# A change to a kernel

A Trainium2 kernel in Tile. Each change is traced through the code before it is run; then its result is given, and at the end why.

## The inputs

From the reference program:

~~~python
D_MODEL = 1024
BATCH = 1
SEQ = 512
DEPTH = 1
D_MIX = D_MODEL
D_A = D_MIX // 2
D_B = D_MIX - D_A
HEAD_DIM = 64
H_A = D_A // HEAD_DIM
H_B = D_B // HEAD_DIM
N_KV = 2
GQA = H_B // N_KV
D_KV = N_KV * HEAD_DIM
CHUNK = 128
CMP_BLOCK = 32
CMP_STRIDE = 16
CMP_HIDDEN = 256
SEL_BLOCK = 64
N_SELECT = 16
WINDOW = 512
Q_BLOCK = 128
N_GATES = 3
D_IN = 2 * D_A + D_B + 6 * D_KV + N_GATES * H_B
D_FF = int(math.ceil(8 * D_MODEL / 3 / 256)) * 256
EPS = 1e-6
NEG = -1e30
FORCE = 1e4
kernel_name = "hybrid_gmlp_nsa_parallel_heads"
_first_inputs = setup_inputs
_narrow_inputs = setup_inputs
~~~

The reference program's inputs, by name, type and shape:

~~~text
x: float32 [1, 512, 1024]
norm_mix_w: float32 [1, 1024]
w_in: float32 [1, 1024, 2328]
gmlp_norm_w: float32 [1, 512]
gmlp_ws: float32 [1, 8, 128, 128]
gmlp_bs: float32 [1, 8, 128]
cmp_pos_k: float32 [1, 32, 64]
cmp_pos_v: float32 [1, 32, 64]
cmp_k_w1: float32 [1, 2048, 256]
cmp_k_w2: float32 [1, 256, 64]
cmp_v_w1: float32 [1, 2048, 256]
cmp_v_w2: float32 [1, 256, 64]
gate_b: float32 [1, 24]
out_norm_a_w: float32 [1, 512]
out_norm_b_w: float32 [1, 512]
w_o: float32 [1, 1024, 1024]
norm_ffn_w: float32 [1, 1024]
w_gate: float32 [1, 1024, 2816]
w_up: float32 [1, 1024, 2816]
w_down: float32 [1, 2816, 1024]
final_norm_w: float32 [1024]
~~~

## The kernel

This version passes the check below. Lines that stand in the diff are not repeated here, as marked.

~~~python
from contextlib import ExitStack
import concourse.bass as bass
import concourse.tile as tile
from concourse import mybir
from concourse.masks import make_identity
from concourse._compat import with_exitstack
F32 = mybir.dt.float32
F32R = mybir.dt.float32r
AF = mybir.ActivationFunctionType
OP = mybir.AluOpType
AX = mybir.AxisListType
PSUM = bass.MemoryType.PSUM
EPS = 1e-6
NEG = -8e30
BIG = 3e38
P = 128
S = 512
NT = S // P
DM = 1024
KD = DM // P
DA = 512
HD = 64
NH = 8
NKV = 2
NCMP = 31
DFF = 2816
NFB = DFF // P
# ... lines 28 to 33 stand in the diff
    tc: tile.TileContext,
    x, norm_mix_w, w_in, gmlp_norm_w, gmlp_ws, gmlp_bs,
    cmp_pos_k, cmp_pos_v, cmp_k_w1, cmp_k_w2, cmp_v_w1, cmp_v_w2,
    gate_b, out_norm_a_w, out_norm_b_w, w_o, norm_ffn_w,
    w_gate, w_up, w_down, final_norm_w,
    out,
):
    nc = tc.nc
# ... lines 42 to 57 stand in the diff
        nc.vector.tensor_tensor(out=o, in0=a, in1=hi.bitcast(F32), op=OP.subtract)
    def copy_a(o, a):
# ... lines 60 to 77 stand in the diff
        nc.tensor.matmul(ps, lhsT=sl, rhs=mh, start=False, stop=last)
    def bcast_row(vec, n, name, tag=None):
# ... lines 80 to 98 stand in the diff
    nc.vector.memset(ones, 1.0)
    mhalf = cp.tile([P, 1], F32, name="mhalf")
    nc.vector.memset(mhalf, -0.5)
    maskw = cp.tile([P, S], F32, name="maskw")
    nc.gpsimd.memset(maskw, 0.0)
    nc.gpsimd.affine_select(out=maskw[:, S - P:], in_=maskw[:, S - P:], compare_op=OP.is_ge, fill=NEG,
                            base=0, pattern=[[-1, P]], channel_multiplier=1)
    cmask = cp.tile([P, NT, 32], F32, name="cmask")
    nc.gpsimd.memset(cmask, 0.0)
    nc.gpsimd.affine_select(out=cmask, in_=cmask, compare_op=OP.is_ge, fill=NEG,
                            base=-31, pattern=[[P, NT], [-16, 32]], channel_multiplier=1)
    valid = cp.tile([P, 1], F32, name="valid")
    nc.gpsimd.memset(valid, 1.0)
    nc.gpsimd.affine_select(out=valid, in_=valid, compare_op=OP.is_ge, fill=0.0,
                            base=-31, pattern=[[0, 1]], channel_multiplier=1)
# ... lines 114 to 169 stand in the diff
            for par in range(2):
                base = z[rows, par:par + 1]
# ... lines 172 to 230 stand in the diff
                nc.tensor.matmul(kc, lhsT=w2_sb[:, c], rhs=hid[:, c].rearrange("p (h n) -> p h n", h=NKV),
                                 start=(c == 0), stop=(c == 1))
            for par in range(2):
                A = KC[:, :, par, par * HD:par * HD + NCMP]
                B = KC[:, :, par, par * HD + 32:par * HD + 32 + NCMP]
                copy_a(A[0:HD], kc)
                copy_a(B[HD:P], kc)
                sub(A[HD:P], kc, A[0:HD])
                sub(B[0:HD], kc, A[0:HD])
        else:
            vc = cps[:NCMP, :, 0:HD]
            for h in range(NKV):
                for c in range(2):
                    nc.tensor.matmul(vc[:, h], lhsT=hid[:, c, h * NCMP:(h + 1) * NCMP], rhs=w2_sb[:, c],
# ... lines 245 to 250 stand in the diff
    nc.gpsimd.memset(gw.bitcast(F32), 0.0)
# ... lines 252 to 358 stand in the diff
        nc.vector.tensor_reduce(out=mx, in_=s, op=OP.max, axis=AX.X)
        nc.vector.tensor_tensor(out=s, in0=s, in1=mx.unsqueeze(2).to_broadcast([P, NH, 32]), op=OP.subtract)
        nc.scalar.activation(s, s, AF.Exp, scale=0.125)
        sm = small([P, NH], f"smc{i}", "smc")
        nc.vector.tensor_reduce(out=sm, in_=s, op=OP.add, axis=AX.X)
        nc.vector.reciprocal(sm, sm)
        if i == 0:
# ... lines 366 to 414 stand in the diff
                PT = t4([P, 2, S], F32R, f"PT_{name}")
                copy_a(PT[:rows, 0], ptf)
# ... lines 417 to 532 stand in the diff
        "gate_b", "out_norm_a_w", "out_norm_b_w", "w_o", "norm_ffn_w",
        "w_gate", "w_up", "w_down", "final_norm_w"]
_OUTS = [((1, 512, 1024), "float32")]
def kernel(**inputs):
    import numpy as _np
    import concourse.bacc as _bacc
    import concourse.tile as _tile
    from concourse import mybir as _mybir
    from concourse.bass_utils import run_bass_kernel_spmd as _run
    nc = _bacc.Bacc("TRN2", target_bir_lowering=False, num_devices=1)
    arrays, args = {}, []
    for name in _INS:
        a = _np.ascontiguousarray(inputs[name])
        arrays[f"in_{name}_dram"] = a
        args.append(nc.dram_tensor(f"in_{name}_dram", a.shape, _mybir.dt.from_np(a.dtype), kind="ExternalInput").ap())
    for i, (shape, dtype) in enumerate(_OUTS):
        dt = _mybir.dt.from_np(_np.dtype(dtype))
        args.append(nc.dram_tensor(f"out_{i}_dram", shape, dt, kind="ExternalOutput").ap())
    with _tile.TileContext(nc) as tc:
        hybrid_gmlp_nsa_kernel(tc, *args)
    r = _run(nc, [arrays], core_ids=[0])
    return r.results[0]["out_0_dram"]
~~~

## The check

Each version is built for the chip and then run in the instruction-level simulator with its race detector on. The run must end, and the outputs must be finite and agree with the reference within bounds. A version can fail by a data race, a semaphore race, a deadlock, NaN or inf, wrong values, a read of memory that it has not written, or a refusal by the build. The simulator fills memory that was never written with NaN and refuses most reads of bytes that still belong to an earlier tile. Tile gives a tile its slot at its first write; tiles of one tag take their slots in the order in which the code first writes them, while other ready work may be reordered; a deadlock over slots is found when the kernel is built. The race detector takes semaphore waits and drains, with what follows from them, as order. Queue order serves between TensorE's matmuls and transposes, except in the row-tile case below; on another engine it does not order a compute instruction's write after an earlier compute instruction's read, whatever the distance. It also counts as data races, when nothing orders them, two engines on one PSUM bank and 32-partition quadrant, reads included; two matmuls from different row tiles of one tiling mode into one bank and quadrant; and two Pool instructions in which different Q7 cores both read or both write the same 16 partitions, the cores being counted from each operand's start partition. A wait on an engine's compute instruction covers its earlier compute instructions. Most reads of SBUF or PSUM bytes last written under another tensor's name are refused, padding included.

## Change 1, to the kernel above

~~~diff
--- before.py
+++ after.py
@@ -28,6 +28,7 @@
 C_U, C_V, C_Q, C_KC, C_KS, C_KW, C_G = 0, 512, 1024, 1536, 1792, 2048, 2304
 NG = 24
 FFN_GROUPS = (12, 10)
+NBIG, NP, NRAW, NSPL, T4, T2 = 11, 3, 3, 4, 3, 5
 @with_exitstack
 def hybrid_gmlp_nsa_kernel(
     ctx: ExitStack,
@@ -42,16 +43,16 @@
     x, out = x[0], out[0]
     w_in, w_o, w_gate, w_up, w_down = w_in[0], w_o[0], w_gate[0], w_up[0], w_down[0]
     cp = ctx.enter_context(tc.tile_pool(name="consts", bufs=1))
-    bp = ctx.enter_context(tc.tile_pool(name="big", bufs=7))
+    bp = ctx.enter_context(tc.tile_pool(name="big", bufs=NBIG))
     wp = ctx.enter_context(tc.tile_pool(name="weights", bufs=2))
     tp = ctx.enter_context(tc.tile_pool(name="temps", bufs=3))
     sp = ctx.enter_context(tc.tile_pool(name="small", bufs=4))
-    def big(shape, dt, name):
-        return bp.tile(shape, dt, tag="big", name=name)
+    def b8(shape, dt, name):
+        return bp.tile(shape, dt, tag="b8", name=name)
     def t4(shape, dt, name):
-        return tp.tile(shape, dt, tag="t4", name=name, bufs=3)
+        return tp.tile(shape, dt, tag="t4", name=name, bufs=T4)
     def t2(shape, dt, name):
-        return tp.tile(shape, dt, tag="t2", name=name, bufs=4)
+        return tp.tile(shape, dt, tag="t2", name=name, bufs=T2)
     def small(shape, name, tag, bufs=4):
         return sp.tile(shape, F32, name=name, tag=tag, bufs=bufs)
     def sub(o, a, hi):
@@ -60,18 +61,21 @@
         nc.scalar.activation(o, a, AF.Copy)
     def scale_p(o, a, s):
         nc.gpsimd.tensor_scalar(out=o, in0=a, scalar1=s, scalar2=1.0, op0=OP.mult, op1=OP.mult)
-    def load_unit(parts, shape, name):
-        raw = wp.tile([P, *shape], F32, tag="wr", name=f"{name}_r")
-        for dst, src in parts:
-            nc.sync.dma_start(dst(raw), src)
-        hi = wp.tile([P, *shape], F32R, tag="wh", name=f"{name}_h")
-        lo = wp.tile([P, *shape], F32R, tag="wl", name=f"{name}_l")
-        copy_a(hi, raw)
-        sub(lo, raw, hi)
-        return hi, lo
+    def load_raw(src, shape, name):
+        raw = wp.tile([P, *shape], F32, tag="wr", name=f"{name}_r", bufs=NRAW)
+        nc.sync.dma_start(raw, src)
+        return raw
+    def split(raw, shape, name):
+        w = wp.tile([P, 2, *shape], F32R, tag="ws", name=f"{name}_s", bufs=NSPL)
+        copy_a(w[:, 0], raw)
+        sub(w[:, 1], raw, w[:, 0])
+        return w[:, 0], w[:, 1]
     def load_cols(w, r0, nk, c0, n, name):
         src = w[r0:r0 + nk * P, c0:c0 + n].rearrange("(k p) f -> p k f", p=P)
-        return load_unit([(lambda r: r, src)], [nk, n], name)
+        return split(load_raw(src, [nk, n], name), [nk, n], name)
+    def after(later, earlier):
+        tc.add_manual_dep(later.ins, earlier.ins.name,
+                          mybir.DependencyInfo(mybir.DependencyClass.NoSync, mybir.DependencyReason.DATA), reason="order")
     def mm3(ps, sh, sl, mh, ml, first, last):
         nc.tensor.matmul(ps, lhsT=sh, rhs=mh, start=first, stop=False)
         nc.tensor.matmul(ps, lhsT=sh, rhs=ml, start=False, stop=False)
@@ -80,19 +84,24 @@
         t = cp.tile([P, DM if tag else n], F32, name=name, tag=tag or name)[:, :n]
         nc.sync.dma_start(t, bass.AP(tensor=vec.tensor, offset=vec.offset, ap=[[0, P], [1, n]]))
         return t
-    x_sb = big([P, NT, DM], F32, "x_sb")
-    for t in range(NT):
-        nc.sync.dma_start(x_sb[:, t], x[t * P:(t + 1) * P])
+    x_sb = [b8([P, 2, DM], F32, f"x_sb{t}") for t in range(2)]
+    def xt(t):
+        return x_sb[t // 2][:, t % 2]
     wrow = t4([1, DM], F32, "wrow")
     nc.scalar.dma_start(wrow, norm_mix_w)
-    u_kcvc = load_cols(w_in, 0, KD, C_KC, 256, "w_kcvc")
+    wv_raw = []
+    for t in range(NT):
+        nc.sync.dma_start(xt(t), x[t * P:(t + 1) * P])
+        if t < NRAW:
+            wv_raw.append(load_raw(w_in[t * 256:(t + 1) * 256, C_V:C_V + 512].rearrange("(k p) f -> p k f", p=P),
+                                   [2, 512], f"wv{t}"))
     vec = cp.tile([80, P], F32, name="vec")
-    nc.scalar.dma_start(vec[0:4], out_norm_a_w[0].rearrange("(k p) -> k p", p=P))
-    nc.scalar.dma_start(vec[4:8], out_norm_b_w[0].rearrange("(k p) -> k p", p=P))
-    nc.scalar.dma_start(vec[8:16], gmlp_bs[0])
+    nc.gpsimd.dma_start(vec[0:4], out_norm_a_w[0].rearrange("(k p) -> k p", p=P))
+    nc.gpsimd.dma_start(vec[4:8], out_norm_b_w[0].rearrange("(k p) -> k p", p=P))
+    nc.gpsimd.dma_start(vec[8:16], gmlp_bs[0])
     for r0, pos in ((16, cmp_pos_k), (48, cmp_pos_v)):
         for c in range(2):
-            nc.scalar.dma_start(vec[r0:r0 + 32, c * HD:(c + 1) * HD], pos[0])
+            nc.gpsimd.dma_start(vec[r0:r0 + 32, c * HD:(c + 1) * HD], pos[0])
     ident = cp.tile([P, P], F32, name="ident")
     make_identity(nc, ident)
     ones = cp.tile([1, P], F32, name="ones")
@@ -114,56 +123,86 @@
     def rstd_of(ssq, n, name):
         ms = small([P, 1], f"ms_{name}", "ms", 8)
         nc.vector.tensor_scalar(out=ms, in0=ssq, scalar1=1.0 / n, scalar2=EPS, op0=OP.mult, op1=OP.add)
-        r = sp.tile([P, 1], F32, name=f"rstd_{name}", tag="rstd", bufs=8)
+        r = small([P, 1], f"rstd_{name}", "rstd", 8)
         nc.gpsimd.tensor_tensor(out=r, in0=ms, in1=mhalf, op=OP.pow)
         return r
     def square_sum(src, junk, name):
-        acc = sp.tile([P, 1], F32, name=f"ssq_{name}", tag="ssq", bufs=8)
+        acc = small([P, 1], f"ssq_{name}", "ssq", 8)
         nc.scalar.activation(junk, src, AF.Square, accum_out=acc)
         return acc
-    def norm_transpose(pool, tag, bufs, x_t, ssq, wb, dst_h, dst_l, t, name):
+    def norm_transpose(x_t, ssq, wb, xs, dst_h, dst_l, t, name):
         r = rstd_of(ssq, DM, name)
-        xs = t4([P, DM], F32, f"xs_{name}")
         for hf in range(2):
             c = slice(hf * 512, hf * 512 + 512)
-            nc.vector.scalar_tensor_tensor(out=xs[:, c], in0=x_t[:, c], scalar=r, in1=wb[hf],
+            nc.vector.scalar_tensor_tensor(out=xs[:, c], in0=x_t[:, c], scalar=r, in1=wb[:, c],
                                            op0=OP.mult, op1=OP.mult)
-            pt = pool.tile([P, 4, P], F32, tag=tag, name=f"pt_{name}_{hf}", bufs=bufs)
+            pt = bank("T", [P, 4, P], f"pt_{name}_{hf}")
             for k in range(4):
                 nc.tensor.transpose(pt[:, k], xs[:, (hf * 4 + k) * P:(hf * 4 + k + 1) * P], ident)
-            d = (slice(None), slice(hf * 4, hf * 4 + 4), slice(t * P, (t + 1) * P))
-            copy_a(dst_h[d], pt)
-            sub(dst_l[d], pt, dst_h[d])
+            d = (slice(None), slice(None), slice(t * P, (t + 1) * P))
+            copy_a(dst_h[hf][d], pt)
+            sub(dst_l[hf][d], pt, dst_h[hf][d])
     zp = tc.tile_pool(name="ps_z", bufs=1, space=PSUM, reuse_waits="tile")
     ps = zp.__enter__()
-    def bank(tag, bufs, shape, name):
-        return ps.tile(shape, F32, tag=tag, name=name, bufs=bufs)
-    wps = [bank("M", 5, [P, 512], f"wps{h}") for h in range(2)]
+    NB = {"M": 2, "S": 2, "T": 3, "O": 1, "G": 4, "D": 4}
+    def bank(tag, shape, name):
+        return ps.tile(shape, F32, tag=tag, name=name, bufs=NB[tag])
+    wbn = cp.tile([P, DM], F32, name="wbn", tag="wb")
     for h in range(2):
-        nc.tensor.matmul(wps[h], lhsT=ones, rhs=wrow[:, h * 512:h * 512 + 512], start=True, stop=True)
-    hT_h = big([P, KD, S], F32R, "hT_h")
-    hT_l = big([P, KD, S], F32R, "hT_l")
-    for t in range(NT):
-        junk = t4([P, DM], F32, f"junk{t}")
-        ssq = square_sum(x_sb[:, t], junk, f"x{t}")
-        norm_transpose(ps, "T", 3, x_sb[:, t], ssq, wps, hT_h, hT_l, t, f"x{t}")
-    vps = bank("T", 3, [P, 512], "vps")
+        wps = bank("S", [P, 512], f"wps{h}")
+        nc.tensor.matmul(wps, lhsT=ones, rhs=wrow[:, h * 512:h * 512 + 512], start=True, stop=True)
+        copy_a(wbn[:, h * 512:h * 512 + 512], wps)
+    hTh = [b8([P, 4, S], F32R, f"hTh{a}") for a in range(2)]
+    hTl = [b8([P, 4, S], F32R, f"hTl{a}") for a in range(2)]
+    for t in range(NT):
+        xs = t4([P, DM], F32, f"xs{t}")
+        ssq = square_sum(xt(t), xs, f"x{t}")
+        norm_transpose(xt(t), ssq, wbn, xs, hTh, hTl, t, f"x{t}")
+    def tokmajor(c0, name, tags, raws=()):
+        zs = [bank(tags[t], [P, 512], f"z_{name}{t}") for t in range(NT)]
+        units = []
+        for g in range(4):
+            if g < len(raws):
+                units.append(split(raws[g], [2, 512], f"w{name}{g}"))
+            else:
+                units.append(load_cols(w_in, g * 256, 2, c0, 512, f"w{name}{g}"))
+        for t in range(NT):
+            ts = slice(t * P, (t + 1) * P)
+            for g, (hi, lo) in enumerate(units):
+                for k in range(2):
+                    kk = g * 2 + k
+                    mm3(zs[t], hTh[kk // 4][:, kk % 4, ts], hTl[kk // 4][:, kk % 4, ts], hi[:, k], lo[:, k],
+                        kk == 0, kk == KD - 1)
+        return zs
+    vnh = b8([P, NT, DA], F32R, "vnh")
+    vnl = b8([P, NT, DA], F32R, "vnl")
+    zs = tokmajor(C_V, "v", "MMSS", wv_raw)
+    gwb = bcast_row(gmlp_norm_w, DA, "gwb", tag="wb2")
+    for t, z in enumerate(zs):
+        gv = t2([P, DA], F32, f"gv{t}")
+        nc.scalar.activation(gv, z, AF.Gelu_apprx_tanh)
+        vf = t2([P, DA], F32, f"vf{t}")
+        ssq = square_sum(gv, vf, f"v{t}")
+        r = rstd_of(ssq, DA, f"v{t}")
+        nc.vector.scalar_tensor_tensor(out=vf, in0=gv, scalar=r, in1=gwb, op0=OP.mult, op1=OP.mult)
+        copy_a(vnh[:, t], vf)
+        sub(vnl[:, t], vf, vnh[:, t])
+    vps = bank("T", [P, 512], "vps")
     nc.tensor.transpose(vps[:, :80], vec, ident[:80, :80])
     vecT = cp.tile([P, 80], F32, name="vecT")
     copy_a(vecT, vps[:, :80])
     w_a, w_b, bsT = vecT[:, 0:4], vecT[:, 4:8], vecT[:, 8:16]
     pos = {"k": vecT[:, 16:48], "v": vecT[:, 48:80]}
-    def fblock(unit, c0, name):
-        hi, lo = unit
-        z = bank("M", 5, [P, S], f"z_{name}")
+    def fblock(c0, name):
+        hi, lo = load_cols(w_in, 0, KD, c0, P, f"w_{name}")
+        z = bank("M", [P, S], f"z_{name}")
         for k in range(KD):
-            mm3(z, hi[:, k, c0:c0 + P], lo[:, k, c0:c0 + P], hT_h[:, k], hT_l[:, k], k == 0, k == KD - 1)
+            mm3(z, hi[:, k], lo[:, k], hTh[k // 4][:, k % 4], hTl[k // 4][:, k % 4], k == 0, k == KD - 1)
         return z
     NX = NKV * NCMP
-    X2b = big([P, 2, 16, 2, NX], F32R, "X2")
     X2 = {}
-    for kv_i, nm in enumerate(("k", "v")):
-        z = fblock(u_kcvc, kv_i * P, f"c{nm}")
+    def blocks(nm, c0):
+        z = fblock(c0, f"c{nm}")
         xf = t4([P, 16, NKV, NCMP], F32, f"xf_{nm}")
         for h in range(NKV):
             rows = slice(h * HD, (h + 1) * HD)
@@ -172,59 +211,43 @@
                 src = bass.AP(tensor=base.tensor, offset=base.offset, ap=[base.ap[0], [2, 16], [16, NCMP]])
                 pv = pos[nm][rows, par::2].unsqueeze(2).to_broadcast([HD, 16, NCMP])
                 nc.vector.tensor_tensor(out=xf[par * HD:(par + 1) * HD, :, h, :], in0=src, in1=pv, op=OP.add)
-        X2[nm] = X2b[:, kv_i]
+        X2[nm] = b8([P, 16, 2, NX], F32R, f"X2_{nm}")
         xff = xf.rearrange("p c h n -> p c (h n)")
         copy_a(X2[nm][:, :, 0, :], xff)
         sub(X2[nm][:, :, 1, :], xff, X2[nm][:, :, 0, :])
-    KAB = big([P, NKV, 2, 2, S], F32R, "KAB")
-    Vt = cp.tile([P, 2, NT, NKV, P], F32R, name="Vt")
-    QS = big([P, NH, S], F32R, "QS")
-    def keys(br, z):
-        for kv in range(NKV):
-            rows = slice(kv * HD, (kv + 1) * HD)
-            A, B = KAB[:, kv, 0, br], KAB[:, kv, 1, br]
-            copy_a(A[0:HD], z[rows])
-            copy_a(B[HD:P], z[rows])
-            hi = A[0:HD] if kv == 0 else B[HD:P]
-            sub(A[HD:P], z[rows], hi)
-            sub(B[0:HD], z[rows], hi)
-    def values(br, z):
-        vT = t2([P, S], F32, f"vT{br}")
-        copy_a(vT, z)
-        pt = bank("T", 3, [P, NT * NKV, HD], f"ptv{br}")
-        for j in range(NT):
-            nc.tensor.transpose(pt[:, 2 * j:2 * j + 2, :], vT[:, j * P:(j + 1) * P], ident)
-        v = Vt[:, br].rearrange("p j k c -> p (j k) c")
-        copy_a(v[:, :, 0:HD], pt)
-        sub(v[:, :, HD:P], pt, v[:, :, 0:HD])
-    for br, c0 in ((0, C_KS), (1, C_KW)):
-        u = load_cols(w_in, 0, KD, c0, 256, f"w_kv{br}")
-        keys(br, fblock(u, 0, f"k{br}"))
-        values(br, fblock(u, P, f"v{br}"))
     sel = cp.tile([2 * NX, NX], F32, name="sel")
     nc.vector.tensor_tensor(out=sel, in0=ident[:2 * NX, 0:NX], in1=ident[:2 * NX, NX:2 * NX], op=OP.add)
     KC = cp.tile([P, NKV, 2, P], F32R, name="KC")
     VC = cp.tile([32, NKV, P], F32R, name="VC")
     nc.gpsimd.memset(KC.bitcast(F32), 0.0)
     nc.gpsimd.memset(VC.bitcast(F32), 0.0)
-    for nm, w1, w2 in (("k", cmp_k_w1, cmp_k_w2), ("v", cmp_v_w1, cmp_v_w2)):
-        w2_sb = cp.tile([P, 2, HD], F32, name=f"w2_{nm}")
-        nc.sync.dma_start(w2_sb, w2[0].rearrange("(k p) d -> p k d", p=P))
-        pre = bank("M", 5, [P, 512], f"pre_{nm}")
-        for g in range(2):
-            hi, lo = load_cols(w1[0], g * 1024, 8, 0, 256, f"w1{nm}{g}")
-            for c in range(8):
-                lhs = X2[nm][:, g * 8 + c].rearrange("p a n -> p (a n)")
-                nc.tensor.matmul(pre[:2 * NX, :256], lhsT=lhs, rhs=hi[:, c], start=(g == 0 and c == 0), stop=False)
-                nc.tensor.matmul(pre[:2 * NX, :256], lhsT=lhs, rhs=lo[:, c], start=False, stop=(g == 1 and c == 7))
+    W1 = {"k": cmp_k_w1, "v": cmp_v_w1}
+    W2 = {"k": cmp_k_w2, "v": cmp_v_w2}
+    PRE, W2S = {}, {}
+    def compress_part(nm, g):
+        if g == 0:
+            PRE[nm] = bank("O", [P, 512], f"pre_{nm}")
+            W2S[nm] = cp.tile([P, 2, HD], F32, name=f"w2_{nm}")
+            nc.sync.dma_start(W2S[nm], W2[nm][0].rearrange("(k p) d -> p k d", p=P))
+        raw = load_raw(W1[nm][0, g * 512:(g + 1) * 512].rearrange("(c p) f -> p c f", p=P), [4, 256], f"w1{nm}{g}")
+        w = wp.tile([P, 4, 2, 256], F32R, tag="ws", name=f"w1{nm}{g}_s", bufs=NSPL)
+        copy_a(w[:, :, 0], raw)
+        sub(w[:, :, 1], raw, w[:, :, 0])
+        for c in range(4):
+            cc = g * 4 + c
+            nc.tensor.matmul(PRE[nm][:2 * NX], lhsT=X2[nm][:, cc].rearrange("p a n -> p (a n)"),
+                             rhs=w[:, c].rearrange("p a f -> p (a f)"), start=(cc == 0), stop=(cc == 15))
+    def compress_end(nm):
+        pre, w2_sb = PRE[nm], W2S[nm]
         pre_sb = t2([P, 256], F32, f"pre_sb_{nm}")
         copy_a(pre_sb[:2 * NX], pre[:2 * NX, :256])
-        hps = bank("M", 5, [P, 2, NX], f"hps_{nm}")
+        nc.vector.tensor_tensor(out=pre_sb[:2 * NX], in0=pre[:2 * NX, 256:], in1=pre_sb[:2 * NX], op=OP.add)
+        hps = bank("T", [P, 2, NX], f"hps_{nm}")
         for c in range(2):
             nc.tensor.matmul(hps[:, c], lhsT=pre_sb[:2 * NX, c * P:(c + 1) * P], rhs=sel, start=True, stop=True)
         hid = t2([P, 2, NX], F32, f"hid_{nm}")
         nc.scalar.activation(hid, hps, AF.Gelu_apprx_tanh)
-        cps = bank("M", 5, [P, NKV, NCMP + 33], f"cps_{nm}")
+        cps = bank("T", [P, NKV, NCMP + 33], f"cps_{nm}")
         if nm == "k":
             kc = cps[:HD, :, 0:NCMP]
             for c in range(2):
@@ -245,6 +268,47 @@
                                      start=(c == 0), stop=(c == 1))
             copy_a(VC[:NCMP, :, 0:HD], vc)
             sub(VC[:NCMP, :, HD:P], vc, VC[:NCMP, :, 0:HD])
+    KAB = [b8([P, 2, 2, S], F32R, f"KAB{kv}") for kv in range(NKV)]
+    Vt = b8([P, 2, NT, NKV, P], F32R, "Vt")
+    QS = [b8([P, 4, S], F32R, f"QS{kv}") for kv in range(NKV)]
+    def keys(br, z):
+        for kv in range(NKV):
+            rows = slice(kv * HD, (kv + 1) * HD)
+            A, B = KAB[kv][:, 0, br], KAB[kv][:, 1, br]
+            copy_a(A[0:HD], z[rows])
+            copy_a(B[HD:P], z[rows])
+            hi = A[0:HD] if kv == 0 else B[HD:P]
+            sub(A[HD:P], z[rows], hi)
+            sub(B[0:HD], z[rows], hi)
+    def values(br, z):
+        vT = t2([P, S], F32, f"vT{br}")
+        copy_a(vT, z)
+        pt = bank("T", [P, NT * NKV, HD], f"ptv{br}")
+        for j in range(NT):
+            nc.tensor.transpose(pt[:, 2 * j:2 * j + 2, :], vT[:, j * P:(j + 1) * P], ident)
+        v = Vt[:, br].rearrange("p j k c -> p (j k) c")
+        copy_a(v[:, :, 0:HD], pt)
+        sub(v[:, :, HD:P], pt, v[:, :, 0:HD])
+    def queries(b):
+        z = fblock(C_Q + b * P, f"q{b}")
+        Q, e = QS[b // 2], 2 * (b % 2)
+        copy_a(Q[0:HD, e], z[0:HD])
+        copy_a(Q[HD:P, e + 1], z[HD:P])
+        sub(Q[HD:P, e], z[0:HD], Q[0:HD, e])
+        sub(Q[0:HD, e + 1], z[HD:P], Q[HD:P, e + 1])
+    blocks("k", C_KC)
+    blocks("v", C_KC + P)
+    work = [lambda: keys(0, fblock(C_KS, "k0")), lambda: values(0, fblock(C_KS + P, "v0")),
+            lambda: queries(0), lambda: queries(1), lambda: queries(2), lambda: queries(3),
+            lambda: keys(1, fblock(C_KW, "k1")), lambda: values(1, fblock(C_KW + P, "v1"))]
+    for g in range(4):
+        work[g]()
+        compress_part("k", g)
+    compress_end("k")
+    for g in range(4):
+        work[4 + g]()
+        compress_part("v", g)
+    compress_end("v")
     g_raw = t2([P, KD, NG], F32, "g_raw")
     nc.sync.dma_start(g_raw, w_in[:, C_G:C_G + NG].rearrange("(k p) f -> p k f", p=P))
     gw = t4([P, KD, P], F32R, "gw")
@@ -252,107 +316,39 @@
     copy_a(gw[:, :, 0:NG], g_raw)
     sub(gw[:, :, 32:32 + NG], g_raw, gw[:, :, 0:NG])
     gb = bcast_row(gate_b, NG, "gb")
-    zg = bank("M", 5, [P, S], "zg")
+    zg = bank("M", [P, S], "zg")
     for k in range(KD):
-        nc.tensor.matmul(zg, lhsT=gw[:, k], rhs=hT_h[:, k], start=(k == 0), stop=False)
-        nc.tensor.matmul(zg, lhsT=gw[:, k], rhs=hT_l[:, k], start=False, stop=(k == KD - 1))
+        nc.tensor.matmul(zg, lhsT=gw[:, k], rhs=hTh[k // 4][:, k % 4], start=(k == 0), stop=False)
+        nc.tensor.matmul(zg, lhsT=gw[:, k], rhs=hTl[k // 4][:, k % 4], start=False, stop=(k == KD - 1))
     gT = t2([64, S], F32, "gT")
     copy_a(gT, zg[:64])
-    ptg = bank("T", 3, [P, NT, 64], "ptg")
+    ptg = bank("T", [P, NT, 64], "ptg")
     for t in range(NT):
         nc.tensor.transpose(ptg[:, t], gT[:, t * P:(t + 1) * P], ident[:64, :64])
     gates = cp.tile([P, NT, NG], F32, name="gates")
     gs = cp.tile([P, NT, NG], F32, name="gs")
     nc.vector.tensor_tensor(out=gs, in0=ptg[:, :, 0:NG], in1=gb.unsqueeze(1).to_broadcast([P, NT, NG]), op=OP.add)
     nc.vector.tensor_tensor(out=gs, in0=ptg[:, :, 32:32 + NG], in1=gs, op=OP.add)
-    for qu in range(2):
-        u = load_cols(w_in, 0, KD, C_Q + qu * 256, 256, f"w_q{qu}")
-        for b in range(2):
-            z = fblock(u, b * P, f"q{qu}{b}")
-            e = qu * 4 + b * 2
-            copy_a(QS[0:HD, e], z[0:HD])
-            copy_a(QS[HD:P, e + 1], z[HD:P])
-            sub(QS[HD:P, e], z[0:HD], QS[0:HD, e])
-            sub(QS[0:HD, e + 1], z[HD:P], QS[HD:P, e + 1])
-    ws = t4([P, NH, P], F32, "ws")
-    nc.sync.dma_start(ws, gmlp_ws[0].rearrange("h t s -> t h s"))
-    nc.gpsimd.affine_select(out=ws, in_=ws, compare_op=OP.is_ge, fill=0.0, base=0,
-                            pattern=[[0, NH], [-1, P]], channel_multiplier=1)
-    wsT = big([P, 2, NH, P], F32R, "wsT")
-    ua = big([P, NT, DA], F32, "ua")
-    for hf in range(2):
-        pt = bank("T", 3, [P, 4, P], f"ptws{hf}")
-        for k in range(4):
-            nc.tensor.transpose(pt[:, k], ws[:, hf * 4 + k], ident)
-        copy_a(wsT[:, 0, hf * 4:hf * 4 + 4], pt)
-        sub(wsT[:, 1, hf * 4:hf * 4 + 4], pt, wsT[:, 0, hf * 4:hf * 4 + 4])
-    gwb = bcast_row(gmlp_norm_w, DA, "gwb", tag="wb")
-    def tokmajor(c0, name):
-        zs = [bank("M", 5, [P, 512], f"z_{name}{t}") for t in range(NT)]
-        for g in range(2):
-            hi, lo = load_cols(w_in, g * 512, 4, c0, 512, f"w_{name}{g}")
-            for t in range(NT):
-                ts = slice(t * P, (t + 1) * P)
-                for k in range(4):
-                    kk = g * 4 + k
-                    mm3(zs[t], hT_h[:, kk, ts], hT_l[:, kk, ts], hi[:, k], lo[:, k], kk == 0, kk == KD - 1)
-        return zs
-    vn = big([P, 2, NT, DA], F32R, "vn")
-    for t, z in enumerate(tokmajor(C_V, "v")):
-        gv = t2([P, DA], F32, f"gv{t}")
-        nc.scalar.activation(gv, z, AF.Gelu_apprx_tanh)
-        vf = t2([P, DA], F32, f"vf{t}")
-        ssq = square_sum(gv, vf, f"v{t}")
-        r = rstd_of(ssq, DA, f"v{t}")
-        nc.vector.scalar_tensor_tensor(out=vf, in0=gv, scalar=r, in1=gwb, op0=OP.mult, op1=OP.mult)
-        copy_a(vn[:, 0, t], vf)
-        sub(vn[:, 1, t], vf, vn[:, 0, t])
-    for t, z in enumerate(tokmajor(C_U, "u")):
-        nc.scalar.activation(ua[:, t], z, AF.Gelu_apprx_tanh)
-    for h2 in range(NH // 2):
-        sv = bank("M", 5, [P, 2, NT, HD], f"sv{h2}")
-        for hh in range(2):
-            h = h2 * 2 + hh
-            c = slice(h * HD, (h + 1) * HD)
-            mm3(sv[:, hh], wsT[:, 0, h], wsT[:, 1, h], vn[:, 0, :, c], vn[:, 1, :, c], True, True)
-            nc.vector.scalar_tensor_tensor(out=ua[:, :, c], in0=sv[:, hh], scalar=bsT[:, h:h + 1],
-                                           in1=ua[:, :, c], op0=OP.add, op1=OP.mult)
+    ua = b8([P, NT, DA], F32, "ua")
+    for t, z in enumerate(tokmajor(C_U, "u", "MMSS")):
+        u_done = nc.scalar.activation(ua[:, t], z, AF.Gelu_apprx_tanh)
     nc.scalar.activation(gs, gs, AF.Exp, scale=-1.0)
     nc.vector.tensor_scalar(out=gs, in0=gs, scalar1=1.0, scalar2=None, op0=OP.add)
     nc.vector.reciprocal(gates, gs)
-    mix_h = big([P, KD, S], F32R, "mix_h")
-    mix_l = big([P, KD, S], F32R, "mix_l")
-    for t in range(NT):
-        junk = t2([P, DA], F32, f"junka{t}")
-        ssq = square_sum(ua[:, t], junk, f"a{t}")
-        r = rstd_of(ssq, DA, f"a{t}")
-        nc.vector.tensor_scalar(out=ua[:, t], in0=ua[:, t], scalar1=r, scalar2=None, op0=OP.mult)
-    for k in range(4):
-        pt = bank("T", 3, [P, NT, P], f"pta{k}")
-        for t in range(NT):
-            nc.tensor.transpose(pt[:, t], ua[:, t, k * P:(k + 1) * P], ident)
-        pf = pt.rearrange("p t c -> p (t c)")
-        nc.scalar.activation(mix_h[:, k], pf, AF.Copy, scale=w_a[:, k:k + 1])
-        nc.vector.scalar_tensor_tensor(out=mix_l[:, k], in0=pf, scalar=w_a[:, k:k + 1],
-                                       in1=mix_h[:, k].bitcast(F32), op0=OP.mult, op1=OP.subtract)
-    zp.__exit__(None, None, None)
-    ap_ = tc.tile_pool(name="ps_a", bufs=1, space=PSUM, reuse_waits="tile")
-    ps = ap_.__enter__()
     STs = []
     for p in range(4):
-        st = bank("M", 2, [P, S], f"st{p}")
+        st = bank("M", [P, S], f"st{p}")
         kv = p // 2
-        nc.tensor.matmul(st, lhsT=KC[:, kv, 0], rhs=QS[:, 2 * p], start=True, stop=False)
-        nc.tensor.matmul(st, lhsT=KC[:, kv, 1], rhs=QS[:, 2 * p + 1], start=False, stop=True)
-        st_sb = t2([P, S], F32, f"st_sb{p}")
+        nc.tensor.matmul(st, lhsT=KC[:, kv, 0], rhs=QS[kv][:, 2 * (p % 2)], start=True, stop=False)
+        nc.tensor.matmul(st, lhsT=KC[:, kv, 1], rhs=QS[kv][:, 2 * (p % 2) + 1], start=False, stop=True)
+        st_sb = tp.tile([P, S], F32, tag="st", name=f"st_sb{p}", bufs=4)
         copy_a(st_sb, st)
         STs.append(st_sb)
-    PC = []
-    for i in range(NT):
-        pt = bank("T", 2, [P, NH, 2, 32], f"ptc{i}")
+    def cmp_probs(i):
+        pt = bank("T", [P, NH, 2, 32], f"ptc{i}")
         for p in range(4):
             nc.tensor.transpose(pt[:, 2 * p:2 * p + 2], STs[p][:, i * P:(i + 1) * P], ident)
-        s = cp.tile([P, NH, 32], F32, name=f"sc{i}")
+        s = sp.tile([P, NH, 32], F32, tag="sc", name=f"sc{i}", bufs=2)
         nc.vector.tensor_tensor(out=s, in0=pt[:, :, 0], in1=cmask[:, i].unsqueeze(1).to_broadcast([P, NH, 32]), op=OP.add)
         nc.vector.tensor_tensor(out=s, in0=pt[:, :, 1], in1=s, op=OP.add)
         mx = small([P, NH], f"mxc{i}", "mxc")
@@ -366,49 +362,26 @@
             nc.vector.tensor_scalar(out=sm, in0=sm, scalar1=valid, scalar2=None, op0=OP.mult)
         nc.vector.tensor_tensor(out=sm, in0=sm, in1=gates[:, i, 0:NH], op=OP.mult)
         nc.vector.tensor_tensor(out=s, in0=s, in1=sm.unsqueeze(2).to_broadcast([P, NH, 32]), op=OP.mult)
-        PC.append(s)
+        return s
+    mixah = b8([P, 4, S], F32R, "mixah")
+    mixal = b8([P, 4, S], F32R, "mixal")
+    mixbh = b8([P, 4, S], F32R, "mixbh")
+    mixbl = b8([P, 4, S], F32R, "mixbl")
     rstd_b = [None] * NT
     for i in range(NT):
         n = (i + 1) * P
+        pc = cmp_probs(i)
         oraw = t2([P, 4, P], F32, f"oraw{i}")
         for kv in range(NKV):
             g = f"{i}_{kv}"
-            Pt = big([P, 4, 2, S], F32, f"P_{g}")
-            nm = small([P, 4, 2], f"nm_{g}", "nm")
-            sm = small([P, 4, 2], f"sm_{g}", "sm")
-            for hh in range(4):
-                h = kv * 4 + hh
-                q = QS[:, h, i * P:(i + 1) * P]
-                if i < 2:
-                    sb = bank("S", 3, [P, 2, n], f"s_{g}_{hh}")
-                    for a in range(2):
-                        nc.tensor.matmul(sb, lhsT=q, rhs=KAB[:, kv, a, :, :n], start=(a == 0), stop=(a == 1))
-                    sbr = [sb[:, 0], sb[:, 1]]
-                else:
-                    sbr = []
-                    for br in range(2):
-                        sb = bank("S", 3, [P, n], f"s_{g}_{hh}{br}")
-                        for a in range(2):
-                            nc.tensor.matmul(sb, lhsT=q, rhs=KAB[:, kv, a, br, :n], start=(a == 0), stop=(a == 1))
-                        sbr.append(sb)
-                for br in range(2):
-                    pr = Pt[:, hh, br, :n]
-                    nc.vector.tensor_tensor_reduce(out=pr, in0=sbr[br], in1=maskw[:, S - n:], scale=-0.125, scalar=BIG,
-                                                   op0=OP.add, op1=OP.min, accum_out=nm[:, hh, br:br + 1])
-                    nc.scalar.activation(pr, pr, AF.Exp, bias=nm[:, hh, br:br + 1], scale=-1.0,
-                                         accum_out=sm[:, hh, br:br + 1])
-            nc.vector.reciprocal(sm, sm)
-            nc.vector.tensor_tensor(out=sm, in0=sm,
-                                    in1=gates[:, i, NH:3 * NH].rearrange("p (b h) -> p h b", b=2)[:, kv * 4:kv * 4 + 4],
-                                    op=OP.mult)
-            for hh in range(4):
-                for br in range(2):
-                    pr = Pt[:, hh, br, :n]
-                    scale_p(pr, pr, sm[:, hh, br:br + 1])
-            o = bank("O", 1, [P, 4, P], f"o_{g}")
+            o = bank("O", [P, 4, P], f"o_{g}")
             of = o.rearrange("p h c -> p (h c)")
+            def softmax(sb, pr, nm, sm):
+                nc.vector.tensor_tensor_reduce(out=pr, in0=sb, in1=maskw[:, S - n:], scale=-0.125, scalar=BIG,
+                                               op0=OP.add, op1=OP.min, accum_out=nm)
+                nc.scalar.activation(pr, pr, AF.Exp, bias=nm, scale=-1.0, accum_out=sm)
             def pv(src, rows, v, first, last, name):
-                pt = bank("T", 2, [P, 4, P], f"ptp_{name}")
+                pt = bank("T", [P, 4, P], f"ptp_{name}")
                 for hh in range(4):
                     nc.tensor.transpose(pt[:rows, hh], src(hh), ident)
                 ptf = pt.rearrange("p h c -> p (h c)")[:rows]
@@ -417,116 +390,164 @@
                 sub(PT[:rows, 1], ptf, PT[:rows, 0])
                 for a in range(2):
                     nc.tensor.matmul(of, lhsT=v, rhs=PT[:rows, a], start=(first and a == 0), stop=(last and a == 1))
-            pv(lambda hh: PC[i][:, kv * 4 + hh], 32, VC[:, kv], True, False, f"{g}_c")
-            for j in range(i + 1):
-                for br in range(2):
-                    pv(lambda hh: Pt[:, hh, br, j * P:(j + 1) * P], P, Vt[:, br, j, kv], False,
-                       j == i and br == 1, f"{g}_{j}{br}")
+            nbr = 2 if i < 2 else 1
+            for b0 in range(0, 2, nbr):
+                Pt = bp.tile([P, 4, nbr, n], F32, tag="P", name=f"P_{g}_{b0}", bufs=NP)
+                nm = small([P, 4, nbr], f"nm_{g}_{b0}", "nm")
+                sm = small([P, 4, nbr], f"sm_{g}_{b0}", "sm")
+                for hh in range(4):
+                    q = QS[kv][:, hh, i * P:(i + 1) * P]
+                    sb = bank("S", [P, nbr, n], f"s_{g}_{hh}{b0}")
+                    for a in range(2):
+                        nc.tensor.matmul(sb, lhsT=q, rhs=KAB[kv][:, a, b0:b0 + nbr, :n], start=(a == 0), stop=(a == 1))
+                    for br in range(nbr):
+                        softmax(sb[:, br], Pt[:, hh, br], nm[:, hh, br:br + 1], sm[:, hh, br:br + 1])
+                nc.vector.reciprocal(sm, sm)
+                gt = gates[:, i, NH:3 * NH].rearrange("p (b h) -> p h b", b=2)[:, kv * 4:kv * 4 + 4, b0:b0 + nbr]
+                nc.vector.tensor_tensor(out=sm, in0=sm, in1=gt, op=OP.mult)
+                for hh in range(4):
+                    for br in range(nbr):
+                        scale_p(Pt[:, hh, br], Pt[:, hh, br], sm[:, hh, br:br + 1])
+                for j in range(i + 1):
+                    for br in range(nbr):
+                        pv(lambda hh: Pt[:, hh, br, j * P:(j + 1) * P], P, Vt[:, b0 + br, j, kv],
+                           b0 + br == 0 and j == 0, False, f"{g}_{j}{b0 + br}")
+            pv(lambda hh: pc[:, kv * 4 + hh], 32, VC[:, kv], False, True, f"{g}_c")
             ol = t2([HD, 4, P], F32, f"ol_{g}")
             copy_a(ol, o[HD:P])
             for par in range(2):
                 nc.vector.tensor_tensor(out=oraw[par * HD:(par + 1) * HD, 2 * kv:2 * kv + 2],
                                         in0=o[0:HD, par::2], in1=ol[:, par::2], op=OP.add)
-        pt = bank("T", 2, [P, 4, P], f"pto{i}")
+        pt = bank("T", [P, 4, P], f"pto{i}")
         for k in range(4):
             nc.tensor.transpose(pt[:, k], oraw[:, k], ident)
         junk = t2([P, 4, P], F32, f"junko{i}")
         ssq = square_sum(pt, junk, f"o{i}")
         rstd_b[i] = rstd_of(ssq, DA, f"o{i}")
-        d = (slice(None), slice(4, 8), slice(i * P, (i + 1) * P))
+        d = (slice(None), slice(None), slice(i * P, (i + 1) * P))
         nc.vector.tensor_tensor(out=oraw, in0=oraw, in1=w_b.unsqueeze(2).to_broadcast([P, 4, P]), op=OP.mult)
-        copy_a(mix_h[d], oraw)
-        sub(mix_l[d], oraw, mix_h[d])
-    x2 = big([P, NT, DM], F32, "x2")
-    for t in range(NT):
-        nc.sync.dma_start(x2[:, t], x[t * P:(t + 1) * P])
-    for part in range(2):
-        us = [load_unit([(lambda r: r, w_o[part * 512 + g * 256:part * 512 + (g + 1) * 256].rearrange("(k p) f -> p k f", p=P))],
-                        [2, DM], f"wo{part}{g}") for g in range(2)]
+        copy_a(mixbh[d], oraw)
+        sub(mixbl[d], oraw, mixbh[d])
+    ws = t4([P, NH, P], F32, "ws")
+    after(nc.sync.dma_start(ws, gmlp_ws[0].rearrange("h t s -> t h s")), u_done)
+    nc.gpsimd.affine_select(out=ws, in_=ws, compare_op=OP.is_ge, fill=0.0, base=0,
+                            pattern=[[0, NH], [-1, P]], channel_multiplier=1)
+    wsT = b8([P, 2, NH, P], F32R, "wsT")
+    for hf in range(2):
+        pt = bank("M", [P, 4, P], f"ptws{hf}")
+        for k in range(4):
+            nc.tensor.transpose(pt[:, k], ws[:, hf * 4 + k], ident)
+        copy_a(wsT[:, 0, hf * 4:hf * 4 + 4], pt)
+        sub(wsT[:, 1, hf * 4:hf * 4 + 4], pt, wsT[:, 0, hf * 4:hf * 4 + 4])
+    for h2 in range(NH // 2):
+        sv = bank("M", [P, 2, NT, HD], f"sv{h2}")
+        for hh in range(2):
+            h = h2 * 2 + hh
+            c = slice(h * HD, (h + 1) * HD)
+            mm3(sv[:, hh], wsT[:, 0, h], wsT[:, 1, h], vnh[:, :, c], vnl[:, :, c], True, True)
+            nc.vector.scalar_tensor_tensor(out=ua[:, :, c], in0=sv[:, hh], scalar=bsT[:, h:h + 1],
+                                           in1=ua[:, :, c], op0=OP.add, op1=OP.mult)
+    for t in range(NT):
+        junk = t2([P, DA], F32, f"junka{t}")
+        ssq = square_sum(ua[:, t], junk, f"a{t}")
+        r = rstd_of(ssq, DA, f"a{t}")
+        nc.vector.tensor_scalar(out=ua[:, t], in0=ua[:, t], scalar1=r, scalar2=None, op0=OP.mult)
+    for k in range(4):
+        pt = bank("M", [P, NT, P], f"pta{k}")
+        for t in range(NT):
+            nc.tensor.transpose(pt[:, t], ua[:, t, k * P:(k + 1) * P], ident)
+        pf = pt.rearrange("p t c -> p (t c)")
+        nc.scalar.activation(mixah[:, k], pf, AF.Copy, scale=w_a[:, k:k + 1])
+        nc.vector.scalar_tensor_tensor(out=mixal[:, k], in0=pf, scalar=w_a[:, k:k + 1],
+                                       in1=mixah[:, k].bitcast(F32), op0=OP.mult, op1=OP.subtract)
+    x2p = [b8([P, 2, DM], F32, f"x2_{a}") for a in range(2)]
+    x2 = [x2p[t // 2][:, t % 2] for t in range(NT)]
+    for t in range(NT):
+        after(nc.sync.dma_start(x2[t], x[t * P:(t + 1) * P]), u_done)
+    for part, (mh, ml) in enumerate(((mixah, mixal), (mixbh, mixbl))):
+        us = [[load_cols(w_o, part * 512 + g * 256, 2, hf * 512, 512, f"wo{part}{hf}{g}") for g in range(2)] for hf in range(2)]
         for t in range(NT):
             ts = slice(t * P, (t + 1) * P)
             for hf in range(2):
                 c = slice(hf * 512, hf * 512 + 512)
-                po = bank("M", 2, [P, 512], f"po{part}{t}{hf}")
+                po = bank("M", [P, 512], f"po{part}{t}{hf}")
                 for k in range(4):
-                    kk = part * 4 + k
-                    hi, lo = us[k // 2]
-                    mm3(po, mix_h[:, kk, ts], mix_l[:, kk, ts], hi[:, k % 2, c], lo[:, k % 2, c], k == 0, k == 3)
+                    hi, lo = us[hf][k // 2]
+                    mm3(po, mh[:, k, ts], ml[:, k, ts], hi[:, k % 2], lo[:, k % 2], k == 0, k == 3)
                 if part == 0:
-                    nc.vector.tensor_tensor(out=x2[:, t, c], in0=po, in1=x2[:, t, c], op=OP.add)
+                    nc.vector.tensor_tensor(out=x2[t][:, c], in0=po, in1=x2[t][:, c], op=OP.add)
                 else:
-                    nc.vector.scalar_tensor_tensor(out=x2[:, t, c], in0=po, scalar=rstd_b[t], in1=x2[:, t, c],
+                    nc.vector.scalar_tensor_tensor(out=x2[t][:, c], in0=po, scalar=rstd_b[t], in1=x2[t][:, c],
                                                    op0=OP.mult, op1=OP.add)
     fwb = bcast_row(norm_ffn_w, DM, "fwb", tag="wb")
-    h2_h = big([P, KD, S], F32R, "h2_h")
-    h2_l = big([P, KD, S], F32R, "h2_l")
-    def two_squares(t, name):
-        s2 = sp.tile([P, 2], F32, name=f"s2_{name}", tag="s2", bufs=4)
+    h2h = [b8([P, 4, S], F32R, f"h2h{a}") for a in range(2)]
+    h2l = [b8([P, 4, S], F32R, f"h2l{a}") for a in range(2)]
+    def two_squares(t, junk, name):
+        s2 = small([P, 2], f"s2_{name}", "s2")
         for hf in range(2):
-            junk = t2([P, 512], F32, f"junk_{name}{hf}")
-            nc.scalar.activation(junk, x2[:, t, hf * 512:hf * 512 + 512], AF.Square, accum_out=s2[:, hf:hf + 1])
-        ssq = sp.tile([P, 1], F32, name=f"ssq_{name}", tag="ssq", bufs=8)
+            c = slice(hf * 512, hf * 512 + 512)
+            nc.scalar.activation(junk[:, c], x2[t][:, c], AF.Square, accum_out=s2[:, hf:hf + 1])
+        ssq = small([P, 1], f"ssq_{name}", "ssq", 8)
         nc.vector.tensor_tensor(out=ssq, in0=s2[:, 0:1], in1=s2[:, 1:2], op=OP.add)
         return ssq
     for t in range(NT):
-        ssq = two_squares(t, f"f{t}")
-        norm_transpose(ps, "T", 2, x2[:, t], ssq, [fwb[:, 0:512], fwb[:, 512:]], h2_h, h2_l, t, f"f{t}")
-    ap_.__exit__(None, None, None)
+        xs = t4([P, DM], F32, f"xf{t}")
+        ssq = two_squares(t, xs, f"f{t}")
+        norm_transpose(x2[t], ssq, fwb, xs, h2h, h2l, t, f"f{t}")
+    zp.__exit__(None, None, None)
     fp = tc.tile_pool(name="ps_f", bufs=1, space=PSUM, reuse_waits="tile")
     ps = fp.__enter__()
     f0 = 0
     onw = None
     for gi, nb in enumerate(FFN_GROUPS):
+        last_group = gi == len(FFN_GROUPS) - 1
         acts = []
         for b in range(nb):
             f = f0 + b
-            srcs = [(lambda r, a=a: r[:, :, a, :], w[:, f * P:(f + 1) * P].rearrange("(k p) c -> p k c", p=P))
-                    for a, w in ((0, w_gate), (1, w_up))]
-            hi, lo = load_unit(srcs, [KD, 2, P], f"wgu{f}")
             pg = []
-            for a in range(2):
-                z = bank("G", 4, [P, S], f"gu{f}{a}")
+            for a, w in ((0, w_gate), (1, w_up)):
+                hi, lo = load_cols(w, 0, KD, f * P, P, f"w{'gu'[a]}{f}")
+                z = bank("G", [P, S], f"gu{f}{a}")
                 for k in range(KD):
-                    mm3(z, hi[:, k, a], lo[:, k, a], h2_h[:, k], h2_l[:, k], k == 0, k == KD - 1)
+                    mm3(z, hi[:, k], lo[:, k], h2h[k // 4][:, k % 4], h2l[k // 4][:, k % 4], k == 0, k == KD - 1)
                 pg.append(z)
             sg = t2([P, S], F32, f"sg{f}")
             nc.scalar.activation(sg, pg[0], AF.Silu)
             nc.vector.tensor_tensor(out=sg, in0=pg[1], in1=sg, op=OP.mult)
-            if b % 4 == 0:
-                acts.append(big([P, 4, 2, S], F32R, f"act{f}"))
-            at = acts[-1][:, b % 4]
+            if b % 2 == 0:
+                acts.append(b8([P, 2, 2, S], F32R, f"act{f}"))
+            at = acts[-1][:, b % 2]
             copy_a(at[:, 0], sg)
             sub(at[:, 1], sg, at[:, 0])
-        if gi == len(FFN_GROUPS) - 1:
+        if last_group:
             onw = bcast_row(final_norm_w, DM, "onw", tag="wb")
-        last_group = gi == len(FFN_GROUPS) - 1
         for hf in range(2):
             c = slice(hf * 512, hf * 512 + 512)
-            pd = [bank("D", 4, [P, 512], f"pd{gi}{hf}{t}") for t in range(NT)]
-            units = []
-            b = 0
-            while b < nb:
-                n = min(4, nb - b)
-                units.append((b, n, load_cols(w_down, (f0 + b) * P, n, hf * 512, 512, f"wd{gi}{hf}{b}")))
-                b += n
-            for ui, (b0, n, (hi, lo)) in enumerate(units):
+            pd = [bank("D", [P, 512], f"pd{gi}{hf}{t}") for t in range(NT)]
+            units = [load_cols(w_down, (f0 + b) * P, 2, hf * 512, 512, f"wd{gi}{hf}{b}") for b in range(0, nb, 2)]
+            tail = NSPL if last_group and hf == 1 else 1
+            chunks = [[u] for u in range(len(units) - tail)] + [list(range(len(units) - tail, len(units)))]
+            for us in chunks:
                 for t in range(NT):
                     ts = slice(t * P, (t + 1) * P)
-                    for k in range(n):
-                        b = b0 + k
-                        at = acts[b // 4][:, b % 4]
-                        mm3(pd[t], at[:, 0, ts], at[:, 1, ts], hi[:, k], lo[:, k], b == 0, b == nb - 1)
+                    for u in us:
+                        hi, lo = units[u]
+                        for k in range(2):
+                            b = 2 * u + k
+                            at = acts[u][:, k]
+                            mm3(pd[t], at[:, 0, ts], at[:, 1, ts], hi[:, k], lo[:, k], b == 0, b == nb - 1)
             for t in range(NT):
-                nc.vector.tensor_tensor(out=x2[:, t, c], in0=pd[t], in1=x2[:, t, c], op=OP.add)
+                nc.vector.tensor_tensor(out=x2[t][:, c], in0=pd[t], in1=x2[t][:, c], op=OP.add)
         f0 += nb
     for t in range(NT):
-        ssq = two_squares(t, f"y{t}")
+        junk = t4([P, DM], F32, f"junky{t}")
+        ssq = two_squares(t, junk, f"y{t}")
         r = rstd_of(ssq, DM, f"y{t}")
         for hf in range(2):
             c = slice(hf * 512, hf * 512 + 512)
-            nc.vector.scalar_tensor_tensor(out=x2[:, t, c], in0=x2[:, t, c], scalar=r, in1=onw[:, c],
+            nc.vector.scalar_tensor_tensor(out=x2[t][:, c], in0=x2[t][:, c], scalar=r, in1=onw[:, c],
                                            op0=OP.mult, op1=OP.mult)
-            nc.sync.dma_start(out[t * P:(t + 1) * P, c], x2[:, t, c])
+            nc.sync.dma_start(out[t * P:(t + 1) * P, c], x2[t][:, c])
     fp.__exit__(None, None, None)
 _INS = ["x", "norm_mix_w", "w_in", "gmlp_norm_w", "gmlp_ws", "gmlp_bs",
         "cmp_pos_k", "cmp_pos_v", "cmp_k_w1", "cmp_k_w2", "cmp_v_w1", "cmp_v_w2",
~~~

### Trace

1. Hunks in order.
- Constants: `NBIG=11, NP=3, NRAW=3, NSPL=4, T4=3, T2=5`.
- Tag `big` (7 slots of 16 KiB) becomes `b8` (11 slots of 8 KiB).
- `load_unit` becomes `load_raw` (tag `wr`, 3 × 4 KiB) and `split` (tag `ws`, 4 × 8 KiB); `after` adds NoSync edges.
- `x_sb` becomes two `b8` tiles; three `wv` raws load early; the `vec` DMAs move to GpSimd.
- One PSUM pool with M2, S2, T3, O1; `wbn` (tag `wb`); `hT` as four `b8` tiles; `tokmajor("v")` moves up; `vnh`, `vnl`, tag `wb2`.
- `X2_k`, `X2_v` in `b8`; `compress_part` accumulates 512 columns in bank O.
- `KAB` (2), `Vt`, `QS` (2) in `b8`, interleaved with compression.
- `ua`, tags `st` and `sc`, `cmp_probs` inside the loop.
- Attention: `Pt` under tag `P`, compressed `pv` last; four `mix` tiles.
- gMLP after attention; `x2p` (2), `h2h`/`h2l` (4); `act` tiles hold 2 blocks instead of 4; `w_down` units of 2.

2. SBUF, bytes per partition. `b8` 90112, `P` 3 × 8192 = 24576, `wr` 12288, `ws` 32768, `t4` 12288, `t2` 10240, `st` 8192: 190464. Consts: `wb` 4096, `wb2` 4096, `vec`/`ident`/`ones`/`cmask` 2048, `maskw` 2048, `mhalf`+`valid` 64, `vecT` 320, `sel` 256, `KC` 2048, `VC` 1024, `w2` 1024, `gb` 96, `gates`+`gs` 768: 17888. Small: 44 slots at 32 bytes = 1408, `sc` 2048. Total 211808. The Trainium skill, SBUF — State Buffer, gives about 208 KiB usable, so about 1 KiB remains. The small-slot padding is assumed; the same sum for the earlier version (184320 + 26080 + 1408) is also 211808. Space fits on these numbers.

3. PSUM. First pool 2+2+3+1 = 8 banks; FFN pool G4 + D4 = 8. `PRE[nm][:2 * NX]` is 512 fp32 columns, one bank, `start=(cc == 0)`, `stop=(cc == 15)`. The add in `compress_end` has one PSUM input, `pre[:2 * NX, 256:]`, and one SBUF input. `sb` is `[P, 2, 256]` at i=1 and `[P, 1, 512]` at i=3, one bank each. In attention `first` is `b0 + br == 0 and j == 0`: that matmul writes all 128 partitions × 512 columns of `of`, and the compressed `pv` closes the group. The groups are well formed.

4. New operands and first reads. The `vec` DMAs go DRAM to SBUF, fp32 to fp32, rows 0 to 79 all written before the transpose. `wbn` is written in both halves by `copy_a`. `xs` serves as junk for ScalarE and is then overwritten by VectorE under the same name, a dependency Tile tracks. `Pt` is written whole by `softmax` over `n` columns. The body of `cmp_probs` between the hunks is printed and reads only `s`, `mx`, `sm`.

5. `ws` slots. `tokmajor` holds 4 units across all t; `w_o` holds 4 per part; the `tail` chunk holds `NSPL` = 4. Each equals the slot count, and each unit's readers have their banks ("MMSS" gives four). None asks for a fifth.

6. `b8` slots, front part, in first-write order. `x_sb0`, `x_sb1`, `hTh0`, `hTl0`, `hTh1`, `hTl1`, `vnh`, `vnl`. The `x_sb` pair is freed after the norm: 6 live. `X2_k`, `X2_v`, `KAB0`, `KAB1`, `Vt` make 11. Does `QS0` block? It needs `X2_k`, last read in `compress_part("k", 3)`. `z_q0` and `z_q1` take the two M banks and finish their matmuls without `QS0`, which frees their `ws` slots; `w1k3` loads, `X2_k` is released, `QS0` proceeds.

7. `QS1` again meets 11 live and needs `X2_v`. `z_q2`, `z_q3` hold both M banks unevacuated, so `w_k1` and `w_v1` sit in two `ws` slots. The other two serve `w1v2` and `w1v3`; bank O was freed by `compress_end("k")`. With ready work reordered, `X2_v` is released and the chain moves.

8. `ua` is the twelfth (`hT` 4, `vn` 2, `KAB` 2, `Vt`, `QS` 2). The `u` matmuls fill M, M, S, S without `ua`, and `zg` has read `hT` already, so four slots open. `ua`, `mixbh`, `mixbl`, `wsT` bring the count to 11. The `sv` matmuls free `vnh`, `vnl`, `wsT` for `mixah`, `mixal`, `x2_0`; `ua` frees for `x2_1`. After attention `KAB`, `Vt`, `QS` leave five slots for the four `h2` tiles. Tight, yet each wait has a release that does not depend on it. The eight `rstd` slots cover o0 to o3 plus a0 to a3.

9. FFN group 0, `nb = 12`. `if b % 2 == 0: acts.append(b8([P, 2, 2, S], F32R, f"act{f}"))` creates `act0, act2, act4, act6, act8, act10`: six tiles. Long-lived `b8` tiles here are `x2_0`, `x2_1` (read by the final stores) and `h2h0`, `h2h1`, `h2l0`, `h2l1` (read through f = 21). 11 − 6 = 5 slots. Before the change the count was 3 + 3 = 6 of 7; now it is 6 + 6 = 12 of 11. Can one tile be released so that `act10` is written?

10. Release of an `act` tile. `at = acts[u][:, k]` is read inside `for hf in range(2)`, so `act0` is last read by the hf=1 matmuls into `pd010` to `pd013`. Tag D has 4 slots, and `pd000` to `pd003` are written first. They are freed by `tensor_tensor(out=x2[t][:, c], in0=pd[t], ...)`, which follows all matmuls into them, including u=5 (b = 10, 11), which read `act10`. So `act10` needs a `b8` slot, the slot needs `act0` (or 2, 4, 6, 8) released, that needs a D bank for hf=1, and the D bank needs `act10`.

11. Release of an `h2` tile instead? It needs the gate and up matmuls of group 1. Their weights are tag `ws`, written in code order after `wd00*` and `wd01*`. Unit `wd0010` is held for `act10`; `wd010`, `wd012`, `wd014` take the other three slots and wait for hf=1 banks. `wg12` never receives a slot. `x2` is read last of all. No release remains, on any schedule, and the cycle is closed.

12. Remaining places. Group 1 needs five `act` tiles, 11 in all, which would fit. The `after` edges put the `ws` and `x2` DMAs and `u_done` in order; the handling of `.ins` is not printed, and nothing here rests on it. Tag `wb` passes `wbn`, `fwb`, `onw` through one slot, each after the earlier tile's last read.

13. Weighing. Space, banks and operands show no refusal. The front `b8` waits resolve through reordering. The FFN group 0 demand of 12 `b8` tiles against `NBIG` = 11 is a cycle certain on every schedule, and slot deadlocks are found at build, before any simulated race or value. The forecast is a deadlock reported by the build at `act10`.

Verdict before the run: it deadlocks (chance of passing: 4 in 100).

### Result

The version deadlocked.

~~~text
DeadlockException: Deadlock detected!
Tile act10_3332 (needed by I-3333, InstActivation from kernel.py::61) is waiting for a slot of tag 'b8' of pool 'big' (bufs=11); all of that tag's slots are held by act0_2677, act2_2808, act4_2939, act6_3070, act8_3201, h2h0_2502, h2h1_2503, h2l0_2504, h2l1_2505, x2_0_2230, x2_1_2231.
Tile pd010_3582 (needed by I-3616, InstMatmult from kernel.py::80) is waiting for a slot of tag 'D' of pool 'ps_f' (bufs=4); all of that tag's slots are held by pd000_3400, pd001_3401, pd002_3402, pd003_3403.
Tile wd016_s_3603 (needed by I-3604, InstActivation from kernel.py::61) is waiting for a slot of tag 'ws' of pool 'weights' (bufs=4); all of that tag's slots are held by wd0010_s_3431, wd010_s_3588, wd012_s_3593, wd014_s_3598.
Tile wg12_r_3764 (needed by I-3765, InstDMACopy from kernel.py::66) is waiting for a slot of tag 'wr' of pool 'weights' (bufs=3); all of that tag's slots are held by wd0110_r_3611, wd016_r_3601, wd018_r_3606.
If the tiles on a line above must be live at the same time, raise bufs= for their tag or give some of them another tag.
  line 572, in kernel: with _tile.TileContext(nc) as tc:
~~~

## Trying a fix

Steps 9 to 11 found it: `act10` needs a twelfth `b8` slot, while six `h2` and `x2` tiles and five `act` tiles hold eleven; `pd010` is the D end of that cycle. One more 8 KiB slot is needed, taken from tag `P`, since about 1 KiB is free.

~~~diff
--- before.py
+++ after.py
@@ -29,5 +29,5 @@
 NG = 24
 FFN_GROUPS = (12, 10)
-NBIG, NP, NRAW, NSPL, T4, T2 = 11, 3, 3, 4, 3, 5
+NBIG, NP, NRAW, NSPL, T4, T2 = 12, 2, 3, 4, 3, 5
 @with_exitstack
 def hybrid_gmlp_nsa_kernel(
~~~

Group 0 needs 6 + 6 = 12 `b8` tiles and now has 12 slots; group 1 needs 11. A `P` slot is also 8192 bytes, so pool `big` stays at 14 × 8192 bytes and the space total does not move. Two `P` slots suffice: each `Pt` is fully read by its own scaling and transposes, and none waits for a later one. The remaining risk is a race or wrong values that the deadlock hid. Chance of passing: 84 in 100.

The patched version passed the check.

The run confirms that twelve `b8` slots and two `P` slots clear the build, finish, and give values within bounds without a race, though the patched version was not run on a chip. The patch cures the fault and adds no ordering edge. It gives up the third `P` slot, and so some room for one branch's softmax to overlap the previous one's transposes. The single hunk was tested by itself; no other place needs mending.

## Why change 1 failed

Tiles of one SBUF or PSUM tag that must be live together cannot outnumber `bufs`; the rule comes from Tile's slot allocation, since a slot is handed on only when the last access to its holder, read or write, is done. What protected these lines before the change was the room in the tag: three `act` tiles of four blocks each, with `x2`, `h2_h` and `h2_l`, made 6 of 7 `big` slots of 16 KiB. Halving these tiles doubles their count to 12 and leaves their bytes at 96 KiB, while the tag went from 112 KiB to 11 slots of 8 KiB, or 88 KiB.

On a chip. The build stops while the instructions are being ordered, so no program exists and nothing reaches a chip.

The trace in hindsight. Steps 9 and 10 decided it and hold: the count of `b8` tiles, then the cycle through tag D. Step 11 is incomplete: it puts the stop of `wg12` on tag `ws`, while the message shows `wg12_r` stopped earlier, at tag `wr`. Step 5 says that no unit asks for a fifth `ws` slot, but in the stopped build `wd016_s` waits for one, because the hf=1 readers of `wd010` to `wd014` have no D bank. That wait follows from the cycle, and the patched version passes with the same four `ws` slots. Step 2 rested on an assumed small-slot padding, and step 12 left open the unprinted handling of `.ins`. The patched version keeps the space total and the `after` calls and passes, so the space fits and those edges do no harm. That the tight waits of steps 6 to 8 resolve with eleven slots is shown by the failing build, whose message names only waits in the FFN; the patched version, with twelve, could not show it.

To carry over. When a change resizes the tiles or slot count of a shared pool tag, recount for each phase the tiles of that tag that must be live at once, in whatever order ready work runs: the long-lived ones plus every tile that a later loop pass reads again. Compare the largest count with `bufs`.
